# Forget-gate projection moved to plain fp32 matmuls spread over four column groups, with its weight split and partial-sum fold reworked to match

A Trainium2 kernel in raw Bass, reviewed for correctness before it was run.

## The reference

~~~python
import jax, jax.numpy as jnp
from jax import lax
import numpy as np
D_MODEL = 1024
BATCH = 1
SEQ = 512
DEPTH = 2
DEC_BATCH = 8
DEC_SEQ = 16
PAST_LEN = 512
CHUNK = 64
MIX_WIDTH = D_MODEL
RET_HEADS = 4
RET_HEAD_DIM = 64
RET_WIDTH = RET_HEADS * RET_HEAD_DIM
FOX_HEADS = 8
FOX_HEAD_DIM = 64
FOX_WIDTH = FOX_HEADS * FOX_HEAD_DIM
CONV_DIM = MIX_WIDTH - RET_WIDTH - FOX_WIDTH
CONV_W = 3
FFN_CONV_W = 3
D_FF = 256 * ((8 * D_MODEL // 3 + 255) // 256)
FOX_QBLOCK = 128
ROPE_BASE = 10000.0
NORM_EPS = 1e-6
PROJ_SIZES = (RET_WIDTH,) * 4 + (FOX_WIDTH,) * 3 + (FOX_HEADS,) + (CONV_DIM,) * 3
PROJ_DIM = sum(PROJ_SIZES)
kernel_name = "hybrid_streaming_retention_fox_conv"
def _rms_norm(x, g):
    xf = x.astype(jnp.float32)
    y = xf * lax.rsqrt(jnp.mean(xf * xf, axis=-1, keepdims=True) + NORM_EPS)
    return (y * g.astype(jnp.float32)).astype(x.dtype)
def _head_group_norm(o, g):
    mu = jnp.mean(o, axis=-1, keepdims=True)
    d = o - mu
    return d * lax.rsqrt(jnp.mean(d * d, axis=-1, keepdims=True) + NORM_EPS) * g.astype(jnp.float32)
def _rotary(x, pos):
    half = x.shape[-1] // 2
    inv_freq = ROPE_BASE ** (-jnp.arange(half, dtype=jnp.float32) / half)
    ang = pos.astype(jnp.float32)[:, None] * inv_freq[None, :]
    cos = jnp.cos(ang)[None, :, None, :]
    sin = jnp.sin(ang)[None, :, None, :]
    xf = x.astype(jnp.float32)
    x1, x2 = xf[..., :half], xf[..., half:]
    return jnp.concatenate([x1 * cos - x2 * sin, x1 * sin + x2 * cos], axis=-1).astype(x.dtype)
def _causal_dwconv(u, hist, w):
    width = w.shape[0]
    s = u.shape[1]
    full = jnp.concatenate([hist.astype(u.dtype), u], axis=1)
    y = full[:, 0:s] * w[0]
    for j in range(1, width):
        y = y + full[:, j:j + s] * w[j]
    return y.astype(u.dtype), full[:, s:]
def _retention(q, k, v, s0):
    L = q.shape[2]
    log_g = jnp.log1p(-jnp.exp2(-5.0 - jnp.arange(RET_HEADS, dtype=jnp.float32)))
    i = jnp.arange(L, dtype=jnp.float32)
    diff = i[:, None] - i[None, :]
    decay = jnp.where(diff[None] >= 0.0,
                      jnp.exp(jnp.maximum(diff, 0.0)[None] * log_g[:, None, None]), 0.0)
    scores = jnp.einsum('bcihd,bcjhd->bchij', q, k) * decay
    o_inner = jnp.einsum('bchij,bcjhe->bcihe', scores, v)
    k_w = k * jnp.exp((L - 1.0 - i)[:, None] * log_g[None, :])[:, :, None]
    ds = jnp.einsum('bcjhd,bcjhe->bchde', k_w, v)
    g_block = jnp.exp(L * log_g)[:, None, None]
    def step(s, ds_c):
        return g_block * s + ds_c, s
    s_fin, s_prev = lax.scan(step, s0, jnp.moveaxis(ds, 1, 0))
    s_prev = jnp.moveaxis(s_prev, 0, 1)
    q_w = q * jnp.exp((i + 1.0)[:, None] * log_g[None, :])[:, :, None]
    o_cross = jnp.einsum('bcihd,bchde->bcihe', q_w, s_prev)
    return o_inner + o_cross, s_fin
def _fox_prompt(q, k, v, logf):
    b, s, h, d = q.shape
    nb = s // FOX_QBLOCK
    scale = d ** -0.5
    c_t = jnp.transpose(jnp.cumsum(logf, axis=1), (0, 2, 1))
    kpos = jnp.arange(s)
    qb = jnp.moveaxis(q.reshape(b, nb, FOX_QBLOCK, h, d), 1, 0)
    cqb = jnp.moveaxis(c_t.reshape(b, h, nb, FOX_QBLOCK), 2, 0)
    qpos = kpos.reshape(nb, FOX_QBLOCK)
    def block(args):
        qi, cqi, pi = args
        sc = jnp.einsum('bqhd,bkhd->bhqk', qi, k, preferred_element_type=jnp.float32) * scale
        sc = sc + cqi[..., None] - c_t[:, :, None, :]
        sc = jnp.where(kpos[None, :] <= pi[:, None], sc, -jnp.inf)
        p = jax.nn.softmax(sc, axis=-1)
        return jnp.einsum('bhqk,bkhd->bqhd', p.astype(v.dtype), v)
    o = lax.map(block, (qb, cqb, qpos))
    return jnp.moveaxis(o, 0, 1).reshape(b, s, h, d)
def _fox_sample(q, k, v, logf, ck, cv, clogf):
    p_len = ck.shape[1]
    n = q.shape[1]
    scale = q.shape[-1] ** -0.5
    k_all = jnp.concatenate([ck.astype(k.dtype), k], axis=1)
    v_all = jnp.concatenate([cv.astype(v.dtype), v], axis=1)
    lf_all = jnp.concatenate([clogf.astype(jnp.float32), logf], axis=1)
    c_t = jnp.transpose(jnp.cumsum(lf_all, axis=1), (0, 2, 1))
    cq = c_t[:, :, p_len:]
    sc = jnp.einsum('bqhd,bkhd->bhqk', q, k_all, preferred_element_type=jnp.float32) * scale
    sc = sc + cq[..., None] - c_t[:, :, None, :]
    mask = jnp.arange(p_len + n)[None, :] <= (p_len + jnp.arange(n))[:, None]
    sc = jnp.where(mask, sc, -jnp.inf)
    p = jax.nn.softmax(sc, axis=-1)
    return jnp.einsum('bhqk,bkhd->bqhd', p.astype(v_all.dtype), v_all)
def _layer(x, pos, hist, prm, prompt):
    (norm_mix, w_in, ret_gn_gain, fox_q_gain, fox_k_gain, fox_f_bias, conv_w,
     w_out, norm_ffn, w_gate, w_up, ffn_conv_w, w_down) = prm
    f32 = jnp.float32
    b, s, _ = x.shape
    h = _rms_norm(x, norm_mix)
    proj = h @ w_in
    split_at = np.cumsum(PROJ_SIZES)[:-1].tolist()
    rq, rk, rv, rg, fq, fk, fv, fl, cb, cc, ch = jnp.split(proj, split_at, axis=-1)
    q = _rotary(rq.reshape(b, s, RET_HEADS, RET_HEAD_DIM), pos).astype(f32)
    k = _rotary(rk.reshape(b, s, RET_HEADS, RET_HEAD_DIM), pos).astype(f32) * RET_HEAD_DIM ** -0.5
    v = rv.reshape(b, s, RET_HEADS, RET_HEAD_DIM).astype(f32)
    if prompt:
        n_c = s // CHUNK
        s0 = jnp.zeros((b, RET_HEADS, RET_HEAD_DIM, RET_HEAD_DIM), f32)
    else:
        n_c = 1
        s0 = hist[3].astype(f32)
    blk = lambda t: t.reshape(b, n_c, s // n_c, RET_HEADS, RET_HEAD_DIM)
    o_ret, ret_state = _retention(blk(q), blk(k), blk(v), s0)
    o_ret = _head_group_norm(o_ret.reshape(b, s, RET_HEADS, RET_HEAD_DIM),
                             ret_gn_gain.reshape(RET_HEADS, RET_HEAD_DIM))
    o_ret = (o_ret.reshape(b, s, RET_WIDTH) * jax.nn.silu(rg.astype(f32))).astype(x.dtype)
    fqh = _rms_norm(fq.reshape(b, s, FOX_HEADS, FOX_HEAD_DIM), fox_q_gain)
    fkh = _rms_norm(fk.reshape(b, s, FOX_HEADS, FOX_HEAD_DIM), fox_k_gain)
    fvh = fv.reshape(b, s, FOX_HEADS, FOX_HEAD_DIM)
    logf = jax.nn.log_sigmoid(fl.astype(f32) + fox_f_bias.astype(f32))
    if prompt:
        o_fox = _fox_prompt(fqh, fkh, fvh, logf)
    else:
        o_fox = _fox_sample(fqh, fkh, fvh, logf, hist[0], hist[1], hist[2])
    o_fox = o_fox.reshape(b, s, FOX_WIDTH).astype(x.dtype)
    u = cc * ch
    conv_hist = jnp.zeros((b, CONV_W - 1, CONV_DIM), u.dtype) if prompt else hist[4]
    y_conv, new_conv = _causal_dwconv(u, conv_hist, conv_w)
    o_conv = (cb * y_conv).astype(x.dtype)
    x = x + jnp.concatenate([o_ret, o_fox, o_conv], axis=-1) @ w_out
    h2 = _rms_norm(x, norm_ffn)
    gate_pre = h2 @ w_gate
    ffn_hist = jnp.zeros((b, FFN_CONV_W - 1, D_FF), gate_pre.dtype) if prompt else hist[5]
    gate_c, new_ffn = _causal_dwconv(gate_pre, ffn_hist, ffn_conv_w)
    x = x + (jax.nn.silu(gate_c) * (h2 @ w_up)) @ w_down
    return x, (fkh, fvh, logf, ret_state, new_conv, new_ffn)
def setup_inputs(seed: int = 0) -> dict:
    key = jax.random.key(seed)
    ks = jax.random.split(key, 24)
    f32 = jnp.float32
    nrm = lambda k, shape, sc: jax.random.normal(k, shape, f32) * sc
    return {
        "x_prompt": nrm(ks[0], (BATCH, SEQ, D_MODEL), 1.0),
        "x_sample": nrm(ks[1], (DEC_BATCH, DEC_SEQ, D_MODEL), 1.0),
        "cache_fox_k": nrm(ks[2], (DEPTH, DEC_BATCH, PAST_LEN, FOX_HEADS, FOX_HEAD_DIM), 1.0),
        "cache_fox_v": nrm(ks[3], (DEPTH, DEC_BATCH, PAST_LEN, FOX_HEADS, FOX_HEAD_DIM), 1.0),
        "cache_fox_logf": jax.nn.log_sigmoid(jax.random.uniform(ks[4], (DEPTH, DEC_BATCH, PAST_LEN, FOX_HEADS), f32, 1.0, 6.0)),
        "state_ret": nrm(ks[5], (DEPTH, DEC_BATCH, RET_HEADS, RET_HEAD_DIM, RET_HEAD_DIM), 0.3),
        "state_conv": nrm(ks[6], (DEPTH, DEC_BATCH, CONV_W - 1, CONV_DIM), 1.0),
        "state_ffn_conv": nrm(ks[7], (DEPTH, DEC_BATCH, FFN_CONV_W - 1, D_FF), 1.0),
        "norm_mix": 1.0 + nrm(ks[8], (DEPTH, D_MODEL), 0.02),
        "w_in": nrm(ks[9], (DEPTH, D_MODEL, PROJ_DIM), D_MODEL ** -0.5),
        "ret_gn_gain": 1.0 + nrm(ks[10], (DEPTH, RET_WIDTH), 0.02),
        "fox_q_gain": 1.0 + nrm(ks[11], (DEPTH, FOX_HEADS, FOX_HEAD_DIM), 0.02),
        "fox_k_gain": 1.0 + nrm(ks[12], (DEPTH, FOX_HEADS, FOX_HEAD_DIM), 0.02),
        "fox_f_bias": jax.random.uniform(ks[13], (DEPTH, FOX_HEADS), f32, 1.0, 6.0),
        "conv_w": nrm(ks[14], (DEPTH, CONV_W, CONV_DIM), CONV_W ** -0.5),
        "w_out": nrm(ks[15], (DEPTH, MIX_WIDTH, D_MODEL), MIX_WIDTH ** -0.5),
        "norm_ffn": 1.0 + nrm(ks[16], (DEPTH, D_MODEL), 0.02),
        "w_gate": nrm(ks[17], (DEPTH, D_MODEL, D_FF), D_MODEL ** -0.5),
        "w_up": nrm(ks[18], (DEPTH, D_MODEL, D_FF), D_MODEL ** -0.5),
        "ffn_conv_w": nrm(ks[19], (DEPTH, FFN_CONV_W, D_FF), FFN_CONV_W ** -0.5),
        "w_down": nrm(ks[20], (DEPTH, D_FF, D_MODEL), D_FF ** -0.5),
    }
def reference(x_prompt, x_sample, cache_fox_k, cache_fox_v, cache_fox_logf, state_ret,
              state_conv, state_ffn_conv, norm_mix, w_in, ret_gn_gain, fox_q_gain, fox_k_gain,
              fox_f_bias, conv_w, w_out, norm_ffn, w_gate, w_up, ffn_conv_w, w_down):
    pos_p = jnp.arange(x_prompt.shape[1], dtype=jnp.int32)
    pos_s = PAST_LEN + jnp.arange(x_sample.shape[1], dtype=jnp.int32)
    y_prompt, y_sample = x_prompt, x_sample
    p_st, s_st = [], []
    for l in range(DEPTH):
        prm = (norm_mix[l], w_in[l], ret_gn_gain[l], fox_q_gain[l], fox_k_gain[l], fox_f_bias[l],
               conv_w[l], w_out[l], norm_ffn[l], w_gate[l], w_up[l], ffn_conv_w[l], w_down[l])
        y_prompt, st = _layer(y_prompt, pos_p, None, prm, True)
        p_st.append(st)
        hist = (cache_fox_k[l], cache_fox_v[l], cache_fox_logf[l], state_ret[l],
                state_conv[l], state_ffn_conv[l])
        y_sample, st = _layer(y_sample, pos_s, hist, prm, False)
        s_st.append(st)
    stk = lambda sts, i: jnp.stack([t[i] for t in sts], axis=0)
    return (y_prompt, y_sample,
            stk(p_st, 0), stk(p_st, 1), stk(p_st, 2), stk(p_st, 3), stk(p_st, 4), stk(p_st, 5),
            stk(s_st, 0), stk(s_st, 1), stk(s_st, 2), stk(s_st, 3), stk(s_st, 4), stk(s_st, 5))
_drawn_inputs = setup_inputs
def setup_inputs(seed=0):
    import zlib
    import numpy as np
    out = dict(_drawn_inputs(seed))
    spreads = {}
    factors = {'ret_gn_gain': 6.532, 'fox_q_gain': 8.0, 'fox_k_gain': 2.873}
    for name, (base, spread) in spreads.items():
        noise = np.random.default_rng([zlib.crc32(name.encode()), seed]).standard_normal(out[name].shape)
        drawn = base * np.exp(spread * noise) if base else spread * noise
        out[name] = __import__('jax').numpy.asarray(drawn.astype(out[name].dtype))
    for name, factor in factors.items():
        out[name] = (out[name] * factor).astype(out[name].dtype)
    return out
~~~

## The kernel before

This version passed the check below.

Parts that the change does not touch are left out, as marked.

~~~python
from contextlib import ExitStack
import numpy as np
import concourse.bass as bass
from concourse import mybir
F32 = mybir.dt.float32
F32R = mybir.dt.float32r
BF16 = mybir.dt.bfloat16
ACT = mybir.ActivationFunctionType
ALU = mybir.AluOpType
X = mybir.AxisListType.X
P = 128
D = 1024
KT = D // P
SEQ, NB, NS, PAST = 512, 8, 16, 512
NTOK = SEQ + NB * NS
TT = NTOK // P
TP = SEQ // P
TS = TP
DEPTH = 2
RH, HD, FH = 4, 64, 8
RW, FW, CW = RH * HD, FH * HD, 256
DFF = 2816
PAIRS = DFF // 256
COL_FL = 4 * RW + 3 * FW
COL_CONV = COL_FL + FH
PROJ = COL_CONV + 3 * CW
EPS = 1e-6
HALF = NTOK // 2
PADDED = 2 + SEQ + NB * (NS + 2)
NY = PADDED - 2
NTAP = NB * 2 + 3
NLAST = 2 + NB * 2
NCT = 2 + DFF // P
NEG = -1e30
XT = KT + KT * NTOK
XT_PARTS = (0, 1, 2, 4, 6, KT)
HUGE = 3e38
SLOTS = 3
WARM = 11
FL, CC, CH, CB, WO, G0 = 4, 22, 24, 26, 28, 36
C0 = 2
SLABS = G0 + 4 + 6 * (PAIRS - 1) + 2
LOOP0 = G0 + 4
DLAST = SLABS - 2
EV = 16
EV_LAST = LOOP0 + EV * (PAIRS - 1)
EVENTS = EV_LAST + 2
assert SLABS % SLOTS == 0 and 6 % SLOTS == 0
CONST = {}
# ... lines 50 to 54 left out
NCONST = _at
def tables():
    p = np.arange(P)
    gamma = 1.0 - 2.0 ** (-5.0 - np.arange(RH))
    c = np.zeros((P, NCONST), np.float32)
    def put(name, a):
        o, n = CONST[name]
        c[:, o:o + n] = np.asarray(a).reshape(P, n)
# ... lines 63 to 66 left out
    put("cs", np.stack([np.cos(ang), np.sin(ang)], 2))
    left = np.stack([SEQ - 1 - (t * P + p) for t in range(TP)] + [NS - 1 - p % NS], 1)
    put("kdec", gamma[None, None, :] ** left[:, :, None] * HD ** -0.5)
    par = p // HD
    put("qdec", np.stack([gamma[2 * hp + par][:, None] ** (p[None, :] % NS + 1) for hp in range(2)], 1))
    put("g16", np.stack([gamma[2 * hp + par] ** NS for hp in range(2)], 1))
    put("tri", (np.arange(896)[None, :] - 384) >= p[:, None])
    same = (p[:, None] // NS) == (p[None, :] // NS)
    put("tris", same & (p[:, None] <= p[None, :]))
    b8 = np.arange(NB)
    put("bmask", (p // NS)[:, None] == b8[None, :])
    put("seen", np.where(np.arange(NS)[None, :] <= p[:, None] % NS, 0.0, NEG))
    put("fsum", (p[:, None] < 2 * FH) & (p[:, None] % FH == np.arange(FH)[None, :]))
    dp = np.where(p[None, None, :] >= p[:, None, None],
                  gamma[None, :, None] ** np.maximum(p[None, None, :] - p[:, None, None], 0), 0.0)
    i = np.arange(P, SEQ)
    dq = np.stack([gamma[2 * hp + par][:, None] ** (i[None, :] - (SEQ - 1.0)) for hp in range(2)], 1)
    ds = np.where((same & (p[None, :] >= p[:, None]))[:, None, :],
                  gamma[None, :, None] ** np.maximum(p[None, None, :] - p[:, None, None], 0), 0.0)
    decay = np.concatenate([dp.reshape(P, -1) * HD ** -0.5, ds.reshape(P, -1) * HD ** -0.5, dq.reshape(P, -1)], 1)
    mb = np.zeros((P, P * 2), np.float32)
    mb[:, 0:P] = np.eye(P)
    mb[:, P:2 * P] = np.where(p[None, :] <= p[:, None], 0.0, NEG)
    return c, decay.astype(np.float32), mb
class Banks:
# ... lines 92 to 130 left out
CHUNK_PARTS = ((0, 0, 3, None), (1, 0, 3, None), (0, 3, TT, None), (1, 3, TT, 0), (2, 0, 2, 1), (2, 2, TT, 2), (3, 0, 2, 3),
               (3, 2, TT, 4))
TURN_BANKS = {"rt": (5, 5, 6, 6, 7), "qT": (7, 7, 2, 2, 1), "kT": (0, 5, 6, 0, 5)}
RET_S = ((0, 1), (2, 3))
FOX_PARTS = ((1,), (2, 0), (3,))
FOX_S = ((4, 5), (6, 0))
FOX_T = (7, 3)
# ... lines 138 to 149 left out
END_BANKS = (2, 0, 7, 3, 1, 4, 7, 1, 5, 6)
TURN0_BANKS = (0, 2, 3, 4, 0, 2, 7, 1, 0, 2)
D_BANKS = (4, 5, 6, 7, 4, 5, 6, 7, 4, 5)
U_BANKS = (6, 7, 4, 5)
WINO = (("a1", "A11", "B11"), ("c1", "S1", "T1"), ("a2", "S2", "T2"), ("b1", "A12", "B21"), ("a3", "S3", "T3"),
        ("c2", "S4", "B22"), ("a4", "A22", "T4"))
WINO_BANKS = {"g": {"a": 0, "b": 1, "c": 2}, "u": {"a": 3, "b": 2, "c": 1}}
WINO_OUT = {"a1": (0, 0), "b1": (0, 0), "c1": (1, 1), "a3": (1, 1), "a2": (0, 1), "c2": (0, 1), "a4": (1, 0)}
WINO_SUMS = (("S1", 1), ("S2", 2), ("S3", 4), ("S4", 5))
RING = (2, 3, 4, 5, 6, 7, 8, 0, 1)
# ... lines 160 to 165 left out
STEPS = NB + 2
K_HOME = (0, 1, 3, 2, 4, 0, 2, 4)
V_HOME = (0, 1, 2, 3, 0, 2, 3, 0)
WO_BANKS = ((3, 1, 2, 0, 4), (5, 6, 7, 3, 1))
AHEAD = {4: 0, 5: 1, 6: 2}
AHEAD_TILES = 2
# ... lines 172 to 260 left out
def build(nc, a):
    with ExitStack() as ctx:
        sems = {}
        def sem(name):
            sems[name] = ctx.enter_context(nc.semaphore(name))
            return sems[name]
        bank = [ctx.enter_context(nc.psum_tensor(f"bank{i}", [P, 512], F32)) for i in range(8)]
        B = Banks([sem(f"full{i}") for i in range(8)], [sem(f"free{i}") for i in range(8)])
# ... lines 269 to 272 left out
        def at(name, shape, dt, offset):
# ... lines 274 to 276 left out
            return nc.alloc_sbuf_tensor_at(name, shape, dt, offset=offset), offset + (n + 31) // 32 * 32
        def own(name, shape, dt=F32):
            t, top[0] = at(name, shape, dt, top[0])
            return t
# ... lines 281 to 311 left out
        ctot = own("ctot", [P, 1])
        wcn = own("wcn", [P, P])
        fbias = own("fbias", [P, FH])
        ftap = own("ftap", [P, 2, 3])
        (fqg, fkg, gng, t2f, qbd, ncp, _, hs0, ncl) = region(
            [("fqg", [P, FW], F32), ("fkg", [P, FW], F32), ("gng", [P, RW], F32)],
            [("t2f", [P, 4, HALF], F32)],
            [("qbd", [P, 2, P], F32), ("ncp", [P, SEQ], F32)],
            [("by_qbd", [P, 2, P], F32), ("hs0", [P, PAST], F32R), ("ncl", [P, PAST], F32R)])
        (gains, os_, nch) = region(
            [("gains", [P, D], F32)],
            [("os", [P, 4, P], F32), ("nch", [P, PAST], F32R)])
        wfl = own("wfl", [P, KT, 2, FH], F32R)
        rb = own("rb", [P, NTOK])
        (xt, fqT, fkT, fv, h11, h12, guhi, gulo, gact, t2h, t2l, s1, s2) = region(
            [("xt", [P, XT], F32)],
            [("fqT", [P, 4, NTOK], F32), ("fkT", [P, 4, NTOK], F32), ("fv", [P, TT, FW], F32)],
            [("h11", [P, 4, HALF], F32), ("h12", [P, 4, HALF], F32)],
            [("guhi", [P, 2, NTOK], F32R), ("gulo", [P, 2, NTOK], F32R), ("gact", [P, 2, NY], F32),
             ("t2h", [P, 4, HALF], F32R), ("t2l", [P, 4, HALF], F32R), ("s1", [P, 512], F32), ("s2", [P, 512], F32)])
        (gs, t4h) = region([("gs", [P, TT, RW], F32)], [("t4h", [P, 4, HALF], F32R)])
        (rT, kw, rv, decp, decq, st, _, decs, s0, _, lfxh, lfxl, rb2, kb, kT, vb, _, pTf, _, ycv, gpad, gu, _, _, t4l, s3, s4, _, _, _, h21, h22,
         _, _, _, xlo, xhi, _, hs1) = region(
            [("rT", [P, 4, NTOK], F32), ("kw", [P, TT, RW], F32), ("rv", [P, TT, RW], F32),
             ("decp", [P, RH, P], F32), ("decq", [P, 2, SEQ - P], F32), ("st", [P, TP - 1, 2 * HD], F32),
# ... lines 337 to 340 left out
            [("below_vb", [P, 3, 4, FW], F32), ("ycv", [P, 2, NY], F32)],
            [("gpad", [P, 2, PADDED], F32), ("gu", [P, 2, NTOK], F32), ("gap", [P, 512], F32),
             ("gap2", [P, CW + DFF], F32), ("t4l", [P, 4, HALF], F32R), ("s3", [P, 512], F32), ("s4", [P, 512], F32)],
            [("by_gpad", [P, 2, PADDED], F32), ("by_gu", [P, 2, NTOK], F32), ("by_gap", [P, 512], F32),
             ("h21", [P, 4, HALF], F32), ("h22", [P, 4, HALF], F32)],
            [("by_gpad2", [P, 2, PADDED], F32), ("by_gu2", [P, 2, NTOK], F32), ("by_gap2", [P, 512], F32),
             ("xlo", [P, 3, 512], F32R), ("xhi", [P, 3, 512], F32R)],
            [("below_hs1", [P, 16, FW], F32), ("hs1", [P, PAST], F32R)])
        (upad, ccs, t3h, t3l, kbo, flr, vm, gnd, gnsq, _, roT, lc, lcd, lexp, lcdl) = region(
            [("upad", [P, 2, PADDED], F32), ("ccs", [P, 2, NTOK], F32)],
            [("t3h", [P, 4, HALF], F32R), ("t3l", [P, 4, HALF], F32R)],
            [("kbo", [P, 4, FW], F32)],
            [("flr", [2 * FH, NTOK], F32)],
            [("vm", [P, 2, 512], F32)],
            [("gnd", [P, TT * RH, HD], F32), ("gnsq", [P, TT * RH, HD], F32)],
            [("to_gnsq", [P, TT * RH * HD], F32), ("roT", [P, 2, SEQ], F32)],
            [("lc", [P, 4, 64], F32), ("lcd", [P, 4, 64], F32R), ("lexp", [P, 64], F32), ("lcdl", [P, 4, 64], F32R)])
        (xn, t1h, t1l, tA, n2, n1, ptr, rso, qw, pf, ps, pTs, ob) = region(
            [("xn", [P, 2, D], F32)],
            [("t1h", [P, 4, HALF], F32R), ("t1l", [P, 4, HALF], F32R)],
            [("tA", [P, 2, 512], F32), ("n2", [P, 2, 512], F32), ("n1", [P, 512], F32)],
            [("ptr", [P, 2, 2, 512], F32), ("rso", [P, 2 * P], F32),
             ("qw", [P, 2, P], F32)],
            [("pf", [P, 3, 2, 512], F32)],
            [("ps", [P, 2, 640], F32), ("pTs", [P, 2, 640], F32), ("ob", [P, 2, P], F32)])
# ... lines 366 to 369 left out
        scr_p = nc.dram_tensor("scr_p", [DEPTH, FH, SEQ], F32).ap()
        scr_r = nc.dram_tensor("scr_r", [DEPTH, TT, P], F32).ap()
        scr_n = nc.dram_tensor("scr_n", [DEPTH, NB * FH, P], F32).ap()
# ... lines 373 to 387 left out
        SS, VAR, RS, FLOOR = 0, 8, 16, 24
        FSS, FVAR, FRS = (32, 176), (80, 224), (128, 272)
        GS, GM, GQ, GV, GR = 320, 340, 360, 380, 400
        NM, RSUM, REC = 420, 452, 484
        SB = 516
# ... lines 393 to 504 left out
        USED = USED0
        STORES = 11
        HIS, CATS = 9, 2
# ... lines 508 to 518 left out
        UNTIL_LOOP = [len(range(s, LOOP0, SLOTS)) for s in range(SLOTS)]
        PER_TURN = (1, 2, 2)
        LOADS = [UNTIL_LOOP[s] + PER_TURN[s] * (PAIRS - 1) + (s > 0) for s in range(SLOTS)]
# ... lines 522 to 530 left out
        def nth(n, l, more=1):
            return l * EVENTS + (n if n < DLAST else EV_LAST + n - DLAST) + more
        def event(e, l, it):
            return it * EV + (l * EVENTS + LOOP0 + e + 1)
        def wait_lo(eng, e, l, it):
            eng.wait_ge(lo_split, event(e, l, it) + SLOTS)
        def nth_sum(kind, i, l, it):
            return it * 8 + (l * 8 * (PAIRS - 1) + (0 if kind == "g" else 4) + i + 1)
        def wait_sum(eng, kind, name, l, it):
            eng.wait_ge(s_sum, nth_sum(kind, int(name[1]) - 1, l, it))
        def width(n):
            return 4 * FH if n in (FL, FL + 1) else 1024
        def forget_part(n, lo_):
            k = 4 * (n - FL)
            return wfl[:, k:k + 4, lo_, :]
        def forget_raw(n):
            return raw[:, slot(n), 0:width(n)].rearrange("p (k n) -> p k n", k=4)
        parted = sem("parted")
        def apart(eng):
            eng.sem_inc(parted, 1)
        block = ctx.enter_context(nc.Block())
        def load_x(eng, t):
            src = a["x_prompt"][0, t * P:(t + 1) * P, :] if t < TP else a["x_sample"].rearrange("b s d -> (b s) d")
            eng.dma_start(x[:, t, :], src).then_inc(x_in[t], 16)
        @block.sync
        def _(sp):
            def w_tile(w, l, k, nk, c, n):
                return w[bass.ds(l, 1)].rearrange("o (k p) n -> p (o k) n", p=P)[:, k:k + nk, c:c + n]
            def load(n, l, src, at_event=None):
                if at_event is None:
                    if l > 0 or n >= SLOTS:
                        sp.wait_ge(lo_split, nth(n, l))
                else:
                    wait_lo(sp, at_event[0], l, at_event[1])
# ... lines 565 to 597 left out
            def first_loads(l, layer):
                sp.dma_start(gains[:, :], a["norm_mix"][bass.ds(layer, 1)].to_broadcast([P, D])).then_inc(gains_in, 16)
                for n in range(SLOTS):
                    load(n, l, slab_src(n, layer))
            def load_xt(i):
                c0, c1 = (KT + NTOK * k if k else 0 for k in XT_PARTS[i:i + 2])
                sp.dma_start(xt[:, c0:c1], a["x_turned"][:, c0:c1]).then_inc(xt_in[i], 16)
            load_xt(0)
            load_xt(1)
# ... lines 607 to 613 left out
            for l in range(DEPTH):
                def one(name):
                    return a[name][bass.ds(l, 1)]
                if l == 0:
                    for t in range(3):
                        load_x(sp, t)
                sp.dma_start(fbias[:, :], one("fox_f_bias").to_broadcast([P, FH])).then_inc(foxg_in, 16)
                if l > 0:
                    sp.wait_ge(gpad_hist, l * PAIRS)
                sp.dma_start(taps[:, :, :], one("taps").rearrange("o p n -> p (o n)").rearrange("p (c n) -> p c n", c=NCT)).then_inc(taps_in, 16)
                sp.dma_start(fqg[:, :], one("fox_q_gain").rearrange("o h d -> o (h d)").to_broadcast([P, FW])).then_inc(foxg_in, 16)
                sp.dma_start(fkg[:, :], one("fox_k_gain").rearrange("o h d -> o (h d)").to_broadcast([P, FW])).then_inc(foxg_in, 16)
                sp.dma_start(gng[:, :], one("ret_gn_gain").to_broadcast([P, RW])).then_inc(foxg_in, 16)
                for n in range(4 if l == 0 else 3, 6):
                    load(n, l, slab_src(n, l))
# ... lines 629 to 652 left out
                sp.wait_ge(rstd, l * (2 * TT) + TT)
                sp.dma_start(scr_r[l].rearrange("t p -> p t"), small[:, RS:RS + TT], allow_slow_non_contiguous=True).then_inc(r_out, 16)
                sp.wait_ge(r_out, 16 * (l + 1))
                if l > 0:
                    sp.wait_ge(y_scaled, 2 * l)
                sp.dma_start(rb[:, :], bass.AP(scr_r.tensor, l * NTOK, [[0, P], [1, NTOK]])).then_inc(rb_in, 16)
                sp.wait_ge(oret, l + 1)
                for blk in range(4):
# ... lines 661 to 719 left out
                load_v(l, 2)
                B.wait_taken(sp, ("fs", len(fox_units()) - 1, 1), l)
                load_v(l, 3)
                B.wait_full(sp, ("fo", 3), l)
# ... lines 724 to 740 left out
                sp.wait_ge(cat_lo, l * CATS + CATS)
                sp.dma_start(gains[:, :], one("norm_ffn").to_broadcast([P, D])).then_inc(gains_in, 16)
                for n in range(34, LOOP0):
                    load(n, l, slab_src(n, l))
# ... lines 745 to 793 left out
        def _(pool):
            turned_before = [sum(1 for t in range(TT) for g in range(2) if B.bank(("hT", 0, t, g)) == b) for b in range(8)]
            for b in range(8):
                pool.sem_inc(B.free[b], 1 + turned_before[b])
                if turned_before[b]:
                    pool.sem_inc(B.full[b], turned_before[b])
            pool.sem_inc(h_hi, 2 * TT)
            pool.sem_inc(xn_ready, TT)
            pool.sem_inc(lo_split, SLOTS)
            pool.sem_inc(x_done, 2 * TT)
            pool.memset(mhalf[:, :], -0.5)
            pool.memset(small[:, :], 0.0)
            pool.drain().then_inc(pool_const, 1)
            def rsqrt(ss, var, rs, n, scale, done, eps=EPS):
                pool.tensor_scalar(col(var, n), col(ss, n), scale, eps, ALU.mult, ALU.add)
                pool.drain()
                pool.tensor_tensor(col(rs, n), col(var, n), mhalf[:, 0:n], ALU.pow).then_inc(done, 1)
            def norm(which, l):
                for t in range(TT):
                    pool.wait_ge(sumsq, l * (2 * TT) + which * TT + t + 1)
                    apart(pool)
                    rsqrt(SS + t, VAR + t, RS + t, 1, 1.0 / D, rstd)
                    if which == 0:
                        pool.tensor_scalar(col(FLOOR + t), col(VAR + t), EPS, 0.0, ALU.mult, ALU.add)
            for l in range(DEPTH):
# ... lines 819 to 905 left out
                pool.drain().then_inc(bnew_ready, 1)
                B.wait_taken(pool, ("fs", len(fox_units()) - 1, 1), l)
                apart(pool)
                for b in range(NB):
# ... lines 910 to 958 left out
                    ffn_last(it * 2 + 4)
                    if further:
                        weight_sums("g", it + 1, it)
                with pool.Fori(0, PAIRS - 2) as it:
                    ffn_side(it, True)
                ffn_side(PAIRS - 2, False)
        @block.scalar
        def _(act):
            split_to = [0]
            def split(n, l):
                wait_loaded(act, n, l)
                if n in (FL, FL + 1):
                    act.activation(forget_part(n, 0), forget_raw(n), ACT.Copy).then_inc(hi_split, 1)
                    return
                act.activation(whi[:, slot(n), 0:width(n)], raw[:, slot(n), 0:width(n)], ACT.Copy).then_inc(hi_split, 1)
            def upto(n, l):
                while split_to[0] <= n:
                    if split_to[0] >= SLOTS or l == 0:
                        wait_used(act, split_to[0] - SLOTS, l)
                    elif split_to[0] == 0:
                        B.wait_full(act, ("u", "loop", "a4"), l - 1, PAIRS - 2)
                    else:
                        B.wait_full(act, ("d", "end", split_to[0] - 1, TT - 1), l - 1)
                    split(split_to[0], l)
                    split_to[0] += 1
            def part_hi(kind, i, l, it):
# ... lines 985 to 988 left out
                else:
                    wait_loaded_loop(act, (0 if kind == "g" else 4) + int(name[2]) - 1, l, it)
                    src = quarter(kind, name)
                act.activation(by_k(part(True, wino_block(kind, i))), src, ACT.Copy).then_inc(hi_split, 1)
            def gate_hi(i, l, it):
                if i < 2:
# ... lines 995 to 1004 left out
            def down_hi(c, l, it):
                wait_loaded_loop(act, 2 + c, l, it)
                act.activation(whi[:, c, :], raw[:, slot(LOOP0 + 2 + c), :], ACT.Copy).then_inc(hi_split, 1)
            def norm(which, l, splits):
                def rounded(t):
                    for g in range(2):
                        B.wait_full(act, ("hT", which, t, g), l)
                        act.activation(hhi[:, 4 * g:4 * g + 4, t * P:(t + 1) * P],
                                       bank[B.bank(("hT", which, t, g))][:, :].rearrange("p (k n) -> p k n", k=4),
                                       ACT.Copy).then_inc(h_hi, 1)
                def second_half(t):
                    c0 = max(HALF - t * P, 0)
# ... lines 1017 to 1035 left out
            def turned_tokens(l):
                def hi(k):
                    if k in XT_PARTS:
                        act.wait_ge(xt_in[XT_PARTS.index(k)], 16)
                    act.activation(hhi[:, k, :], xt[:, KT + NTOK * k:KT + NTOK * (k + 1)], ACT.Copy,
                                   scale=xt[:, k:k + 1]).then_inc(xt_hi, 1)
                hi(0)
                hi(1)
                wait_loaded(act, 0, l)
                act.activation(whi[:, 0, 512:], raw[:, 0, 512:], ACT.Copy).then_inc(hi_split, 1)
                split_to[0] = 1
                upto(1, l)
# ... lines 1048 to 1082 left out
            for l in range(DEPTH):
                split_to[0] = 0
                def evac(key, out, l, it=None, view=None, scale=1.0):
                    B.wait_full(act, key, l, it)
                    src = bank[B.bank(key)][:, :] if view is None else view(bank[B.bank(key)])
                    act.activation(out, src, ACT.Copy, scale=scale).then_inc(B.free[B.bank(key)], 1)
                def token_scale(t):
                    return col(RS + t)
                def quad(b):
                    return b[:, :].rearrange("p (c n) -> p c n", c=4)
                if l == 0:
                    turned_tokens(l)
                    token_squares()
                else:
                    norm(0, l, {0: 0, 2: 1, 3: 2})
                    squares_behind(l)
                if l == 0:
                    act.dma_start(maskb[:, :], a["c_masks"]).then_inc(masks_in, 16)
                upto(FL + 1, l)
                upto(C0 + 4, l)
                for half in range(2):
                    evac(("fl", half), flr[:, half * HALF:(half + 1) * HALF], l, view=lambda b: b[0:2 * FH, 0:HALF])
                upto(C0 + 6, l)
                def silu_tile(t):
                    B.wait_full(act, ("c", 1, t), l)
                    bk = bank[B.bank(("c", 1, t))]
                    act.wait_ge(rstd, l * (2 * TT) + t + 1)
                    act.activation(gs[:, t, :], bk[:, 256:512], ACT.Silu, scale=token_scale(t)).then_inc(silu_ready, 1)
                    act.activation(rv[:, t, :], bk[:, 0:256], ACT.Copy, scale=token_scale(t)).then_inc(B.free[B.bank(("c", 1, t))], 1)
                def turned(name, dst, n, l):
                    for t in range(TT):
                        if name == "rt" and t == TT - 1:
                            for t_ in range(2):
                                silu_tile(t_)
# ... lines 1117 to 1152 left out
                B.wait_full(act, "cs", l)
                act.activation(ncp[0:FH, :], bank[B.bank("cs")][0:FH, :], ACT.Copy, scale=-1.0).then_inc(B.free[B.bank("cs")], 1)
                B.wait_full(act, "cc", l)
                act.activation(nch[0:64, :].rearrange("r (k p) -> r k p", k=4),
# ... lines 1157 to 1165 left out
                NU = len(units)
                def tokens_hi(g):
                    w_ = 256 if g < 2 else P
                    B.wait_full(act, ("orT", g), l)
                    act.activation(hhi[:, 0:2, 256 * g:256 * g + w_],
                                   bank[B.bank(("orT", g))][:, :].rearrange("p (r c) -> p r c", r=2)[:, :, 0:w_],
                                   ACT.Copy).then_inc(cat_hi, 1)
                for n in range(NU + 3):
                    if n == NU:
# ... lines 1175 to 1186 left out
                    if n < NU:
# ... lines 1188 to 1195 left out
                        if n == 5:
                            B.wait_taken(act, ("cb_", 1, 1), l)
                            act.activation(hhi[:, 6:8, :], oc[:, :, :], ACT.Copy).then_inc(cat_hi, 1)
                    if n >= 3 and n % 3 == 2:
                        key = ("fo", n // 3 - 1)
                        B.wait_full(act, key, l)
                        act.activation(hhi[:, 1 + n // 3, 0:SEQ], bank[B.bank(key)][:, :], ACT.Copy).then_inc(cat_hi, 1)
                def exps(n):
                    act.wait_ge(smax, l * NB + n + 1)
# ... lines 1205 to 1220 left out
                B.wait_taken(act, ("po", STEPS - 1), l)
                act.activation(hhi[:, 2:6, SEQ:], os_[:, :, :], ACT.Copy).then_inc(cat_hi, 1)
                upto(G0 - 1, l)
                norm(1, l, {0: G0, 3: G0 + 1, 4: G0 + 2})
# ... lines 1225 to 1240 left out
                def t_high(i):
                    name = f"T{i}"
                    act.wait_ge(t_sum, l * 4 + i)
                    act.activation(t_hi_lo[name][0][:, :, :], t_full[name][:, :, :], ACT.Copy).then_inc(t_hi, 1)
                def first_tap(ft, nth_):
                    act.wait_ge(gpad_hist, nth_ + (l * PAIRS + 1))
# ... lines 1247 to 1282 left out
                def pair(it, further, first=False):
# ... lines 1284 to 1288 left out
                    act.wait_ge(gu_done, it + (l * PAIRS + 1))
                    act.activation(guhi[:, :, :], gu[:, :, :], ACT.Copy).then_inc(gu_hi, 1)
                    if not first:
                        copied("g", "c1", it)
# ... lines 1293 to 1320 left out
                    else:
# ... lines 1322 to 1326 left out
                        act.wait_ge(gu_first, l + 1)
                        act.activation(guhi[:, 0, 0:HALF], gu[:, 0, 0:HALF], ACT.Copy).then_inc(gu_hi_end, 1)
                        B.wait_full(act, ("u", "loop", "a3"), l, it)
                        split(DLAST + 1, l)
                pair(0, True, first=True)
                with act.Fori(1, PAIRS - 2) as it:
                    pair(it, True)
                pair(PAIRS - 2, False)
                act.wait_ge(gu_mid, l + 1)
                act.activation(guhi[:, 0, HALF:], gu[:, 0, HALF:], ACT.Copy).then_inc(gu_hi_end, 1)
                act.wait_ge(gu_done, l * PAIRS + PAIRS)
                act.activation(guhi[:, 1, :], gu[:, 1, :], ACT.Copy).then_inc(gu_hi_end, 1)
        @block.vector
        def _(dve):
            split_to = [0]
            def split(n, l):
                dve.wait_ge(hi_split, nth(n, l))
                if n in (FL, FL + 1):
                    dve.tensor_tensor(forget_part(n, 1), forget_raw(n), forget_part(n, 0).bitcast(F32),
                                      ALU.subtract).then_inc(lo_split, 1)
                    return
                s_, w_ = slot(n), width(n)
                dve.tensor_tensor(wlo[:, s_, 0:w_], raw[:, s_, 0:w_], whi[:, s_, 0:w_].bitcast(F32),
                                  ALU.subtract).then_inc(lo_split, 1)
            def upto(n, l):
                while split_to[0] <= n:
                    split(split_to[0], l)
                    split_to[0] += 1
            def part_lo(kind, i, l, it):
                name = WINO[i][1]
                dve.wait_ge(hi_split, event(wino_event(kind, i), l, it))
                s_ = wino_block(kind, i)
                src = by_k(sums[name][:, :]) if name in sums else quarter(kind, name)
                dve.tensor_tensor(by_k(part(False, s_)), src, by_k(part(True, s_).bitcast(F32)),
                                  ALU.subtract).then_inc(lo_split, 1)
            def down_lo(c, l, it):
                dve.wait_ge(hi_split, event(7 + c, l, it))
                dve.tensor_tensor(wlo[:, c, :], raw[:, slot(LOOP0 + 2 + c), :], whi[:, c, :].bitcast(F32),
                                  ALU.subtract).then_inc(lo_split, 1)
            def lo(out, full_, hi):
                return dve.tensor_tensor(out, full_, hi.bitcast(F32), ALU.subtract)
            def norm(which, l, splits, before=lambda t: None):
                def remainder(t):
                    for g in range(2):
                        key = ("hT", which, t, g)
                        dve.wait_ge(h_hi, l * (4 * TT) + which * (2 * TT) + 2 * t + g + 1)
                        lo(hlo[:, 4 * g:4 * g + 4, t * P:(t + 1) * P],
                           bank[B.bank(key)][:, :].rearrange("p (k n) -> p k n", k=4),
                           hhi[:, 4 * g:4 * g + 4, t * P:(t + 1) * P]).then_inc(B.free[B.bank(key)], 1)
                for t in range(TT + 1):
                    if which == 0 or t != TP - 1:
# ... lines 1378 to 1408 left out
            def turned_tokens(l):
                def rest(k):
                    dve.wait_ge(xt_hi, k + 1)
                    dve.scalar_tensor_tensor(out=hlo[:, k, :], in0=xt[:, KT + NTOK * k:KT + NTOK * (k + 1)], scalar=xt[:, k:k + 1],
                                             in1=hhi[:, k, :].bitcast(F32), op0=ALU.mult, op1=ALU.subtract).then_inc(xt_lo, 1)
                dve.wait_ge(w_first_in, 16)
                dve.tensor_copy(whi[:, 0, 0:512], raw[:, 0, 0:512]).then_inc(w_first_hi, 1)
# ... lines 1416 to 1418 left out
                rest(1)
                dve.wait_ge(hi_split, 1)
                lo(wlo[:, 0, 512:], raw[:, 0, 512:], whi[:, 0, 512:]).then_inc(lo_split, 1)
                split_to[0] = 1
                upto(1, l)
# ... lines 1424 to 1429 left out
            for l in range(DEPTH):
# ... lines 1431 to 1476 left out
                dve.wait_ge(kw_ready, l * TT + TT)
                B.wait_full(dve, "flT", l)
                dve.wait_ge(foxg_in, l * 64 + 64)
                forget = bank[B.bank("flT")][:, 0:40].rearrange("p (t h) -> p t h", t=TT)
                bias = fbias[:, :].unsqueeze(1).to_broadcast([P, TT, FH])
                dve.tensor_tensor(lf[:, :, :], forget, col(RS, TT).unsqueeze(2).to_broadcast([P, TT, FH]),
                                  ALU.mult).then_inc(B.free[B.bank("flT")], 1)
                dve.drain()
                dve.tensor_tensor(lf[:, :, :], lf[:, :, :], bias, ALU.add)
# ... lines 1486 to 1549 left out
                for hp in range(2):
                    key = ("ro", hp)
                    dve.tensor_tensor(gnd[:, 0:16, :].rearrange("p (t h r) d -> p t h r d", t=TP, h=2)[:, :, hp],
                                      bank[B.bank(key)][:, :].rearrange("p (t r d) -> p t r d", t=TP, r=2),
                                      by_pair(col(GM, 16), hp).unsqueeze(3).to_broadcast([P, TP, 2, HD]),
                                      ALU.subtract).then_inc(B.free[B.bank(key)], 1)
                dve.tensor_tensor(gnd[:, 16:20, :], bank[B.bank("rsoT")][:, 0:4 * HD].rearrange("p (g d) -> p g d", g=4),
                                  col(GM + 16, 4).unsqueeze(2).to_broadcast([P, 4, HD]),
                                  ALU.subtract).then_inc(B.free[B.bank("rsoT")], 1)
                dve.drain().then_inc(gn_d, 1)
                upto(C0 + 11, l)
# ... lines 1561 to 1569 left out
                for c in (2, 3):
# ... lines 1571 to 1601 left out
                    if c == 2:
# ... lines 1603 to 1630 left out
                        dve.tensor_tensor(lexp[:, :].rearrange("p (b h) -> p b h", h=FH),
                                          lf[:, TS, :].unsqueeze(1).to_broadcast([P, NB, FH]),
                                          K("bmask").unsqueeze(2).to_broadcast([P, NB, FH]), ALU.mult).then_inc(lexp_ready, 1)
                        upto(k_ + 6, l)
                upto(C0 + 19 + 3, l)
# ... lines 1636 to 1685 left out
                NU = len(units)
# ... lines 1687 to 2002 left out
        def _(pe):
# ... lines 2004 to 2013 left out
            def ready(n, l):
                pe.wait_ge(lo_split, nth(n, l, SLOTS + 1))
            def wait_h(which, l, t):
                for g in range(2):
# ... lines 2018 to 2100 left out
            for l in range(DEPTH):
                def slab_by_row():
# ... lines 2103 to 2115 left out
                    pe.wait_ge(xt_hi, 2)
                    pe.wait_ge(hi_split, 1)
                    for out, ts in tiles:
                        mm(out, hhi[:, 1, ts], whi[:, 0, 512:], False, False)
# ... lines 2120 to 2144 left out
                else:
                    norm(0, l, first_slabs)
                    first_slabs(TT)
                    chunk0(2, l)
                    chunk0(3, l)
                for i in range(2):
                    ready(FL + i, l)
                for half in range(2):
                    key = ("fl", half)
                    B.wait_room(pe, key, l)
                    ts = slice(half * HALF, half * HALF + HALF)
                    for k in range(KT):
                        for h_ in (hhi, hlo):
                            ins = mm(bank[B.bank(key)][0:2 * FH, 0:HALF], wfl[:, k, :, :].rearrange("p s n -> p (s n)"),
                                     h_[:, k, ts], k == 0 and h_ is hhi, k == KT - 1 and h_ is hlo)
                        if half == 1 and k == 3:
                            ins.then_inc(slab_used, 1)
                    fill(ins, key)
                chunk(1, l, "rt", lambda t: pe.wait_ge(rot_ready, l * TT + t + 1))
                for half in range(2):
                    B.wait_taken(pe, ("fl", half), l)
                pieces = iter([(i, t) for i in range(3) for t in range(3)])
                def chunk2(i, tiles, l):
                    tm_slab(C0 + 8 + i, i, i == 3, (hhi, hlo), 2, 2 * i, [("c", 2, t) for t in range(TT)], l, tiles=tiles)
                def piece(l):
                    i, t = next(pieces)
                    chunk2(i, [t], l)
                for _ in range(2):
                    piece(l)
                B.wait_room(pe, "flT", l)
                for t in range(TT):
                    ins = mm(bank[B.bank("flT")][:, t * FH:(t + 1) * FH], flr[:, t * P:(t + 1) * P], K("fsum")[0:2 * FH, :], True, True)
                fill(ins, "flT")
                B.wait_all_taken(pe, [("rt", t) for t in range(TT)] + [("c", 1, t) for t in range(TT)], l)
                def scores(hp):
                    for par in range(2):
                        B.wait_room(pe, ("rs", hp, par), l)
                    for c in range(TP):
                        ts = slice(c * P, (c + 1) * P)
                        for par in range(2):
                            r0 = 64 * par
                            key = ("rs", hp, par)
                            ins = mm(bank[B.bank(key)][:, ts], rT[r0:r0 + 64, 2 + hp, ts], rT[r0:r0 + 64, hp, ts], True, True)
                            if c == TP - 1:
# ... lines 2189 to 2279 left out
                chunk2(3, range(TT), l)
                chunk(3, l, "qT", lambda t: pe.wait_ge(fn_ready, l * (2 * TT) + t + 1))
                chunk(4, l, "kT", lambda t: pe.wait_ge(fn_ready, l * (2 * TT) + TT + t + 1))
                pe.wait_ge(lf_ready, l + 1)
                B.wait_room(pe, "cs", l)
# ... lines 2285 to 2331 left out
                NU = len(units)
# ... lines 2333 to 2508 left out
INS = ("x_prompt", "x_sample", "cache_fox_k", "cache_fox_v", "cache_fox_logf", "state_ret", "state_conv",
       "state_ffn_conv", "norm_mix", "w_in", "ret_gn_gain", "fox_q_gain", "fox_k_gain", "fox_f_bias", "conv_w",
       "w_out", "norm_ffn", "w_gate", "w_up", "ffn_conv_w", "w_down")
LAID_OUT = ("cache_fox_k", "state_conv", "state_ffn_conv", "conv_w", "ffn_conv_w")
OUTS = (("y_prompt", (1, SEQ, D)), ("y_sample", (NB, NS, D)),
# ... lines 2514 to 2517 left out
RESULTS = ("y_prompt", "y_sample", "p_fox_k", "p_fox_v", "p_fox_logf", "p_ret", "p_conv", "p_ffn",
           "s_fox_k", "s_fox_v", "s_fox_logf", "s_ret", "s_conv", "s_ffn")
def kernel(**inputs):
# ... lines 2521 to 2537 left out
    a = {name: nc.dram_tensor("in_" + name, list(v.shape), types.get(name, F32), kind="ExternalInput").ap()
         for name, v in arrays.items()}
    for name, shape in OUTS:
        a[name] = nc.dram_tensor("out_" + name, list(shape), F32, kind="ExternalOutput").ap()
# ... lines 2542 to 2550 left out
~~~

## The change

The eight-column forget projection no longer splits its weight into high and low float32r parts. `wfl` keeps one fp32 copy, and each contraction tile `k` writes a 32-row column group at partitions `32 * (k % 4)`, so that four small matmuls can share the array. `fsum` then folds rows 0–7 of every group during the transpose to token order. In layer 0 the norm gain is multiplied into the weights and the raw turned tokens `xt` stream directly, while layer 1 streams `hhi` and `hlo` viewed as fp32 and needs no vector work on the weights.

~~~diff
--- before.py
+++ after.py
@@ -75,9 +75,9 @@
     put("tris", same & (p[:, None] <= p[None, :]))
     b8 = np.arange(NB)
     put("bmask", (p // NS)[:, None] == b8[None, :])
     put("seen", np.where(np.arange(NS)[None, :] <= p[:, None] % NS, 0.0, NEG))
-    put("fsum", (p[:, None] < 2 * FH) & (p[:, None] % FH == np.arange(FH)[None, :]))
+    put("fsum", p[:, None] % 32 == np.arange(FH)[None, :])
     dp = np.where(p[None, None, :] >= p[:, None, None],
                   gamma[None, :, None] ** np.maximum(p[None, None, :] - p[:, None, None], 0), 0.0)
     i = np.arange(P, SEQ)
     dq = np.stack([gamma[2 * hp + par][:, None] ** (i[None, :] - (SEQ - 1.0)) for hp in range(2)], 1)
@@ -320,9 +320,9 @@
             [("by_qbd", [P, 2, P], F32), ("hs0", [P, PAST], F32R), ("ncl", [P, PAST], F32R)])
         (gains, os_, nch) = region(
             [("gains", [P, D], F32)],
             [("os", [P, 4, P], F32), ("nch", [P, PAST], F32R)])
-        wfl = own("wfl", [P, KT, 2, FH], F32R)
+        wfl = own("wfl", [P, KT * FH + 32])
         rb = own("rb", [P, NTOK])
         (xt, fqT, fkT, fv, h11, h12, guhi, gulo, gact, t2h, t2l, s1, s2) = region(
             [("xt", [P, XT], F32)],
             [("fqT", [P, 4, NTOK], F32), ("fkT", [P, 4, NTOK], F32), ("fv", [P, TT, FW], F32)],
@@ -349,9 +349,9 @@
         (upad, ccs, t3h, t3l, kbo, flr, vm, gnd, gnsq, _, roT, lc, lcd, lexp, lcdl) = region(
             [("upad", [P, 2, PADDED], F32), ("ccs", [P, 2, NTOK], F32)],
             [("t3h", [P, 4, HALF], F32R), ("t3l", [P, 4, HALF], F32R)],
             [("kbo", [P, 4, FW], F32)],
-            [("flr", [2 * FH, NTOK], F32)],
+            [("flr", [P, NTOK], F32)],
             [("vm", [P, 2, 512], F32)],
             [("gnd", [P, TT * RH, HD], F32), ("gnsq", [P, TT * RH, HD], F32)],
             [("to_gnsq", [P, TT * RH * HD], F32), ("roT", [P, 2, SEQ], F32)],
             [("lc", [P, 4, 64], F32), ("lcd", [P, 4, 64], F32R), ("lexp", [P, 64], F32), ("lcdl", [P, 4, 64], F32R)])
@@ -539,11 +539,11 @@
         def wait_sum(eng, kind, name, l, it):
             eng.wait_ge(s_sum, nth_sum(kind, int(name[1]) - 1, l, it))
         def width(n):
             return 4 * FH if n in (FL, FL + 1) else 1024
-        def forget_part(n, lo_):
-            k = 4 * (n - FL)
-            return wfl[:, k:k + 4, lo_, :]
+        def forget_part(n):
+            c = 4 * FH * (n - FL)
+            return wfl[:, c:c + 4 * FH].rearrange("p (k n) -> p k n", k=4)
         def forget_raw(n):
             return raw[:, slot(n), 0:width(n)].rearrange("p (k n) -> p k n", k=4)
         parted = sem("parted")
         def apart(eng):
@@ -802,8 +802,9 @@
             pool.sem_inc(lo_split, SLOTS)
             pool.sem_inc(x_done, 2 * TT)
             pool.memset(mhalf[:, :], -0.5)
             pool.memset(small[:, :], 0.0)
+            pool.memset(wfl[:, KT * FH:], 0.0)
             pool.drain().then_inc(pool_const, 1)
             def rsqrt(ss, var, rs, n, scale, done, eps=EPS):
                 pool.tensor_scalar(col(var, n), col(ss, n), scale, eps, ALU.mult, ALU.add)
                 pool.drain()
@@ -967,9 +968,9 @@
             split_to = [0]
             def split(n, l):
                 wait_loaded(act, n, l)
                 if n in (FL, FL + 1):
-                    act.activation(forget_part(n, 0), forget_raw(n), ACT.Copy).then_inc(hi_split, 1)
+                    act.activation(forget_part(n), forget_raw(n), ACT.Copy).then_inc(hi_split, 1)
                     return
                 act.activation(whi[:, slot(n), 0:width(n)], raw[:, slot(n), 0:width(n)], ACT.Copy).then_inc(hi_split, 1)
             def upto(n, l):
                 while split_to[0] <= n:
@@ -1100,9 +1101,9 @@
                     act.dma_start(maskb[:, :], a["c_masks"]).then_inc(masks_in, 16)
                 upto(FL + 1, l)
                 upto(C0 + 4, l)
                 for half in range(2):
-                    evac(("fl", half), flr[:, half * HALF:(half + 1) * HALF], l, view=lambda b: b[0:2 * FH, 0:HALF])
+                    evac(("fl", half), flr[:, half * HALF:(half + 1) * HALF], l, view=lambda b: b[:, 0:HALF])
                 upto(C0 + 6, l)
                 def silu_tile(t):
                     B.wait_full(act, ("c", 1, t), l)
                     bk = bank[B.bank(("c", 1, t))]
@@ -1341,10 +1342,14 @@
             split_to = [0]
             def split(n, l):
                 dve.wait_ge(hi_split, nth(n, l))
                 if n in (FL, FL + 1):
-                    dve.tensor_tensor(forget_part(n, 1), forget_raw(n), forget_part(n, 0).bitcast(F32),
-                                      ALU.subtract).then_inc(lo_split, 1)
+                    if l == 0:
+                        k = 4 * (n - FL)
+                        dve.tensor_tensor(forget_part(n), forget_part(n), xt[:, k:k + 4].unsqueeze(2).to_broadcast([P, 4, FH]),
+                                          ALU.mult).then_inc(lo_split, 1)
+                    else:
+                        dve.sem_inc(lo_split, 1)
                     return
                 s_, w_ = slot(n), width(n)
                 dve.tensor_tensor(wlo[:, s_, 0:w_], raw[:, s_, 0:w_], whi[:, s_, 0:w_].bitcast(F32),
                                   ALU.subtract).then_inc(lo_split, 1)
@@ -2153,11 +2158,14 @@
                     key = ("fl", half)
                     B.wait_room(pe, key, l)
                     ts = slice(half * HALF, half * HALF + HALF)
                     for k in range(KT):
-                        for h_ in (hhi, hlo):
-                            ins = mm(bank[B.bank(key)][0:2 * FH, 0:HALF], wfl[:, k, :, :].rearrange("p s n -> p (s n)"),
-                                     h_[:, k, ts], k == 0 and h_ is hhi, k == KT - 1 and h_ is hlo)
+                        r = slice(32 * (k % 4), 32 * (k % 4) + 32)
+                        moving = ([xt[:, KT + NTOK * k + half * HALF:KT + NTOK * k + half * HALF + HALF]] if l == 0
+                                  else [h_[:, k, ts].bitcast(F32) for h_ in (hhi, hlo)])
+                        for i, h_ in enumerate(moving):
+                            ins = mm(bank[B.bank(key)][r, 0:HALF], wfl[:, FH * k:FH * k + 32], h_, k < 4 and i == 0,
+                                     k >= 4 and i == len(moving) - 1)
                         if half == 1 and k == 3:
                             ins.then_inc(slab_used, 1)
                     fill(ins, key)
                 chunk(1, l, "rt", lambda t: pe.wait_ge(rot_ready, l * TT + t + 1))
@@ -2172,9 +2180,9 @@
                 for _ in range(2):
                     piece(l)
                 B.wait_room(pe, "flT", l)
                 for t in range(TT):
-                    ins = mm(bank[B.bank("flT")][:, t * FH:(t + 1) * FH], flr[:, t * P:(t + 1) * P], K("fsum")[0:2 * FH, :], True, True)
+                    ins = mm(bank[B.bank("flT")][:, t * FH:(t + 1) * FH], flr[:, t * P:(t + 1) * P], K("fsum"), True, True)
                 fill(ins, "flT")
                 B.wait_all_taken(pe, [("rt", t) for t in range(TT)] + [("c", 1, t) for t in range(TT)], l)
                 def scores(hp):
                     for par in range(2):
~~~

## The check

The check is the build for the chip, then a run in the instruction-level simulator with its race detector on. The run must end, and the outputs must be finite and agree with the reference within bounds. The ways it can end:

A. it passes
B. a data race: two accesses to the same memory (SBUF, PSUM or DRAM) that nothing orders, a PSUM bank conflict among them
C. a semaphore race: a wait that different increments can meet, or an increment or clear that is not ordered with a wait and can change what the wait sees
D. deadlock or hang: instructions wait on each other for ever, whether the build finds the cycle, the simulator stops, or the run times out
E. NaN or inf turns up in an output or on the way
F. wrong values: finite, but they differ from the reference by more than the check allows
G. a read of memory that was never written or still holds another tile's data, or an access out of bounds
H. the build refuses the kernel: no space, an operand or instruction that the hardware rules do not allow, or a check of the builder such as low-precision accumulation
I. the chip stops the program with an error

## The review, before the run

**Layout and initialisation.** `wfl` has 8·8+32 = 96 columns. The widest read, `wfl[:, FH * k:FH * k + 32]` at k=7, ends at 88. Columns 64–95 come from `pool.memset(wfl[:, KT * FH:], 0.0)`, and both halves are awaited by `ready(FL + i, l)`. Rows 8–31 of each group hold finite products with other k's weights. `p % 32 == arange(8)` discards them. Safe.

The pad reaches PE transitively: pool_const, a waiter, a split, then `lo_split`. ACT's `token_squares()` presumably writes sums into `small`, which the pool also clears. If so, ACT must already wait for `pool_const` before `upto(FL + 1, l)`. Probably safe, but the wait itself is not shown.

**PSUM.** Each quadrant opens with `k < 4 and i == 0` and closes at k+4. The Trainium skill's PSUM page says `first_mm` clears one bank over the written quadrants only, so four open groups in one bank are independent. All 128 rows × 320 columns are written before `b[:, 0:HALF]` is evacuated. Start partitions 0/32/64/96 with 32 rows are legal, and both operands are plain fp32.

**Reuse of xt.** PE now reads `xt` later in layer 0. The overlays `fqT`, `fkT` and `fv` are filled from banks that PE fills after the `fl` matmuls, so those writes are ordered. `flr` grows to 128 partitions at the same byte width, and its neighbours are full-height. Safe.

**Numerics.** In layer 0, (w·g)·x equals w·(g·x), and RS is still applied at `lf`. In layer 1, hhi+hlo against the full fp32 weight is at least as accurate as before. Safe.

**Semaphore counts.** One `hi_split` and one `lo_split` per slab are kept, and the `slab_used` line is unchanged. No deadlock.

**Least trusted: `dve.sem_inc(lo_split, 1)` in layer 1.** Every other DVE increment of `lo_split` shown rides on a `tensor_tensor` and fires at its completion. This one is a bare semaphore instruction. The skill's PSUM page says semaphore ops run on the sequencer, which waits only for dispatch of earlier engine instructions and not for their completion.

`upto` issues slabs in order, so slab 3 precedes FL=4. Let E = EVENTS. After slabs 0–2 of layer 1, `lo_split` is E+6. PE's `ready(3, l)` waits for `nth(3, l, SLOTS+1)` = E+7, meant to be the completion of `tensor_tensor(wlo[:, 0, ...])`.

FL's bare increment is gated only by `hi_split` for slab 4. ACT posts that after FL's load and after `wait_used` for slab 1. The FL load waits for `lo_split` ≥ E+5, which is slab 1. None of this implies that DVE has finished slab 3.

Slab 3's subtract covers 1024 fp32 elements, about 1.2 µs. ACT's FL copy covers only 32 columns, so it can finish inside that window. FL's increment, and then FL+1's, can therefore take the count to E+7 first.

Two waits can then be met by the wrong increment:
- PE may read `wlo` slot 0 while DVE is still writing it.
- SP's load of slab 6 waits for `nth(6, l)` = E+7 and may overwrite `raw` slot 0 while slab 3's subtract reads it.

No drain stands in `split`, and a completed wait on `hi_split` says nothing about DVE's own queue. A drain in the unseen code between the two splits, or a simulator that retires `sem_inc` behind earlier vector work, would close this. Layer 0 is unaffected, since there the increment rides on the gain multiply. The same hole could be reported as a data race on `wlo` or `raw`, but the ambiguous wait is the more direct finding.

Chances: A 0.25, B 0.10, C 0.54, D 0.01, E 0.01, F 0.03, G 0.02, H 0.03, I 0.01.

Forecast: C

## The result

The version failed with a semaphore race.

~~~text
SemaphoreRace: SP (I-531) waits for semaphore $145 lo_split >= 209, which can be met by DVE (I-4604) (incremented it to 209) and also by DVE (I-4606) (incremented it to 210): on hardware the wait may pass after either.
~~~

## The repair

A later version passed the same check. Against the failing version:

~~~diff
--- before.py
+++ after.py
@@ -1342,19 +1342,19 @@
             split_to = [0]
             def split(n, l):
                 dve.wait_ge(hi_split, nth(n, l))
                 if n in (FL, FL + 1):
                     if l == 0:
                         k = 4 * (n - FL)
                         dve.tensor_tensor(forget_part(n), forget_part(n), xt[:, k:k + 4].unsqueeze(2).to_broadcast([P, 4, FH]),
                                           ALU.mult).then_inc(lo_split, 1)
                     else:
-                        dve.sem_inc(lo_split, 1)
+                        dve.tensor_copy(forget_part(n), forget_raw(n)).then_inc(lo_split, 1)
                     return
                 s_, w_ = slot(n), width(n)
                 dve.tensor_tensor(wlo[:, s_, 0:w_], raw[:, s_, 0:w_], whi[:, s_, 0:w_].bitcast(F32),
                                   ALU.subtract).then_inc(lo_split, 1)
             def upto(n, l):
                 while split_to[0] <= n:
                     split(split_to[0], l)
                     split_to[0] += 1
             def part_lo(kind, i, l, it):
~~~

## Why

**The fault.** In layer 1, `split` handles the two forget slabs (FL = 4 and FL + 1 = 5) with a bare `dve.sem_inc(lo_split, 1)`. For other slabs, `lo_split` rises on a `tensor_tensor(...).then_inc(lo_split, 1)`, which fires when that subtract completes. The waits on `lo_split` compare against a total, so each count must stand for the slabs up to it being finished. A bare increment breaks that. It is a sequencer operation and does not follow the completion of the Vector work issued before it.

**The arithmetic.** PAIRS is 2816 // 256 = 11. G0 is 36, LOOP0 is 40 and EV is 16. EV_LAST is 40 + 16·10 = 200, and EVENTS is 202.

Pool starts the semaphore with `pool.sem_inc(lo_split, SLOTS)`, which is 3. Layer 0 then adds 202, giving 205. In layer 1, slabs 0, 1 and 2 bring it to 208, slab 3 to 209 and slab 4, the first forget slab, to 210.

SP loads slab n after `sp.wait_ge(lo_split, nth(n, l))`. For slab 6 in layer 1 that is 202 + 6 + 1 = 209, the number in the message. The wait is meant to say that slab 3's subtract has finished with `raw` slot 0, which slab 6 will overwrite.

By these counts the instruction that reaches 209 (I-4604) is slab 3's subtract. The one that reaches 210 (I-4606) is slab 4's bare increment. `split` begins with `dve.wait_ge(hi_split, nth(n, l))`, which fits the one number between them.

Apart from issue order on DVE, slab 4's increment is gated only by `hi_split`. If slab 3's subtract is still running, the increment can bring the count to 209 by itself and SP's wait passes early. PE's `ready(3, l)`, whose call lies in lines left out, waits for `nth(3, l, SLOTS + 1)`, also 209. It has the same hole for `wlo` slot 0, although the message names only SP.

Layer 0 does not have this fault. There the forget slabs' increments ride on the `tensor_tensor` that multiplies by `xt[:, k:k + 4]`.

**The repair.** It changes one line. The bare increment becomes `dve.tensor_copy(forget_part(n), forget_raw(n)).then_inc(lo_split, 1)`. The increment now belongs to an engine instruction behind slab 3's subtract in the Vector queue, which is in order, so it comes after the subtract's own.

The copied data is redundant. ACT has already written `forget_raw(n)` into `forget_part(n)`, and the `hi_split` wait orders that write before the copy. The copy earns its place as a carrier for the increment.

This cures the fault and does not merely silence the check, because 209 can now be reached only by slab 3. The later version passed with this one line altered. The 32-row column groups, the new `fsum`, the full-height `flr`, the zeroed pad of `wfl` and the direct reading of `xt` therefore needed no change.

**Not settled.** The numbers I-4604 and I-4606 are tied to slabs by counting, not by a listing. No run shows whether ACT posts the forget slab's `hi_split` early enough for the counts to cross in practice. A `dve.drain()` carrying the increment would be another way to order it; not run.

## On a chip

Yes, it could: an early 209 would let SP load slab 6 into `raw` slot 0 while slab 3's subtract still reads it, or let PE read an unfinished `wlo` slot 0, giving silently wrong products in layer 1. This rests on the code and on the Trainium skill's page "PSUM — Partial Sum Buffer", which says that the sequencer waits only for dispatch of earlier engine instructions and that an increment on a trailing sequencer instruction is not a completion signal. The tool message also says the wait may pass after either on hardware; whether the timing would expose it is not shown.

## The review in hindsight

The review was right in letter, line and wait. It kept asking what each increment stands for after finding the totals correct ("One `hi_split` and one `lo_split` per slab are kept"). The deciding step was "This one is a bare semaphore instruction", followed by the count that put slab 3 at E+7 and by the point that slab 4's increment is gated only by `hi_split`.

With E = 202, its "SP's load of slab 6 waits for `nth(6, l)` = E+7" is exactly the reported `lo_split >= 209`. It also named PE's `ready(3, l)`, which waits for the same value and which the message does not mention. It left open that a drain in code it could not see might close the gap; the message shows that none did. No real flaw stands out.

## What to carry to other kernels

When an engine's work for one step disappears but its semaphore count must stay, do not replace the instruction with a bare `sem_inc` where engine work issued before it may be unfinished and the count must stand for that work too. The totals still add up, but that increment can overtake the completion of the engine work issued before it and stand in for it. Look for an engine instruction, not a sequencer operation, on the same engine, issued after that work, or a drain there, to carry the increment, and for each waiter ask which other increments could reach the same value first. Check every layer or trip separately, since here one branch carried its increment correctly and the other did not.
